# A change to a kernel

A Trainium2 kernel in raw Bass. Each change is traced through the code before it is run; then its result is given, and at the end why.

## The inputs

From the reference program:

~~~python
D_MODEL = 1024
BATCH = 1
SEQ = 2048
DEPTH = 1
DEC_BATCH = 8
DEC_SEQ = 1
PAST_LEN = 16384
PAGE_SIZE = 128
POOL_WIDTH = D_MODEL // 2
POOL_WINDOWS = (2, 4, 8, 16)
N_POOL_GROUPS = len(POOL_WINDOWS)
POOL_GROUP = POOL_WIDTH // N_POOL_GROUPS
POOL_BUF = max(POOL_WINDOWS) - 1
CONV_WIDTH = D_MODEL - POOL_WIDTH
CONV_K = 31
CONV_BUF = CONV_K - 1
D_MIX = POOL_WIDTH + CONV_WIDTH
D_IN = POOL_WIDTH + 2 * CONV_WIDTH
N_EXPERTS = 64
N_EXPERT_GROUPS = 8
TOPK_GROUPS = 4
TOP_K = 8
D_EXPERT = D_MODEL // 4
ROUTED_SCALE = 2.5
EXPERT_BLOCK = 128
EPS = 1e-6
kernel_name = "hybrid_pool_conformer_moe_adaln_step"
_drawn_inputs = setup_inputs
def setup_inputs(seed: int = 0) -> dict:
    key = jax.random.key(seed)
    ks = jax.random.split(key, 32)
    f32 = jnp.float32
    n = lambda k, shape, s: jax.random.normal(k, shape, f32) * s
    D = D_MODEL
    return {
        "x_prompt": n(ks[0], (BATCH, SEQ, D), 1.0),
        "x_sample": n(ks[1], (DEC_BATCH, DEC_SEQ, D), 1.0),
        "state_pool": n(ks[2], (DEPTH, DEC_BATCH, POOL_BUF, POOL_WIDTH), 1.0),
        "state_conv": n(ks[3], (DEPTH, DEC_BATCH, CONV_BUF, CONV_WIDTH), 1.0),
        "c_prompt": n(ks[4], (BATCH, D), 1.0),
        "c_sample": n(ks[5], (DEC_BATCH, D), 1.0),
        "w_ada": n(ks[6], (DEPTH, D, 6 * D), 0.5 * D ** -0.5),
        "b_ada": n(ks[7], (DEPTH, 6 * D), 0.01),
        "g_mix": 1.0 + n(ks[8], (DEPTH, D), 0.1),
        "w_in": n(ks[9], (DEPTH, D, D_IN), D ** -0.5),
        "w_pool": n(ks[10], (DEPTH, N_POOL_GROUPS, POOL_GROUP, POOL_GROUP), POOL_GROUP ** -0.5),
        "pool_scale": 1.0 + n(ks[11], (DEPTH, POOL_WIDTH), 0.1),
        "w_dw": n(ks[12], (DEPTH, CONV_K, CONV_WIDTH), CONV_K ** -0.5),
        "b_dw": n(ks[13], (DEPTH, CONV_WIDTH), 0.01),
        "ln_g": 1.0 + n(ks[14], (DEPTH, CONV_WIDTH), 0.1),
        "ln_b": n(ks[15], (DEPTH, CONV_WIDTH), 0.01),
        "w_out": n(ks[16], (DEPTH, D_MIX, D), D_MIX ** -0.5),
        "g_ffn": 1.0 + n(ks[17], (DEPTH, D), 0.1),
        "w_router": n(ks[18], (DEPTH, D, N_EXPERTS), D ** -0.5),
        "b_router": n(ks[19], (DEPTH, N_EXPERTS), 0.01),
        "w_gate": n(ks[20], (DEPTH, N_EXPERTS, D, D_EXPERT), D ** -0.5),
        "w_up": n(ks[21], (DEPTH, N_EXPERTS, D, D_EXPERT), D ** -0.5),
        "w_down": n(ks[22], (DEPTH, N_EXPERTS, D_EXPERT, D), D_EXPERT ** -0.5),
        "ws_gate": n(ks[23], (DEPTH, D, D_EXPERT), D ** -0.5),
        "ws_up": n(ks[24], (DEPTH, D, D_EXPERT), D ** -0.5),
        "ws_down": n(ks[25], (DEPTH, D_EXPERT, D), D_EXPERT ** -0.5),
        "w_ada_final": n(ks[26], (D, 2 * D), 0.5 * D ** -0.5),
        "b_ada_final": n(ks[27], (2 * D,), 0.01),
        "g_final": 1.0 + n(ks[28], (D,), 0.1),
    }
def setup_inputs(seed=0):
    import zlib
    import numpy as np
    out = dict(_drawn_inputs(seed))
    spreads = {}
    factors = {'b_dw': 7.062, 'ln_b': 23.045, 'b_ada_final': 4.337}
    for name, (base, spread) in spreads.items():
        noise = np.random.default_rng([zlib.crc32(name.encode()), seed]).standard_normal(out[name].shape)
        drawn = base * np.exp(spread * noise) if base else spread * noise
        out[name] = __import__('jax').numpy.asarray(drawn.astype(out[name].dtype))
    for name, factor in factors.items():
        out[name] = (out[name] * factor).astype(out[name].dtype)
    return out
~~~

## The kernel

This version passes the check below. Parts that the changes do not touch are left out, as marked.

~~~python
from contextlib import ExitStack, contextmanager
import concourse.bass as bass
from concourse import mybir
F32 = mybir.dt.float32
F32R = mybir.dt.float32r
BF16 = mybir.dt.bfloat16
I32 = mybir.dt.int32
U32 = mybir.dt.uint32
ACT = mybir.ActivationFunctionType
ALU = mybir.AluOpType
AX = mybir.AxisListType
ds = bass.ds
P = 128
D = 1024
KD = D // P
# ... lines 16 to 19 left out
NC = NS + 1
PW = 512
CH = PW // P
DIN = 3 * PW
ZC = DIN // P
POOLB, CONVB, TAPS = 15, 30, 31
NE, NG, TOPG, TOPK = 64, 8, 4, 8
# ... lines 27 to 31 left out
SUP = 256
TPS = SUP // P
NSUP = SEQ // SUP
NTILE = SEQ // P
# ... lines 36 to 41 left out
MAXB = (T * TOPK) // P + NE
NBT = MAXB + 7
NORD = NE + 1
BEGINS, GOES_ON, FLAGS = 1, 2, 4
UG, UD = KD, KE * D // 512
UW = UG + UD
FB = 4
# ... lines 49 to 55 stand in the diff
        self.base, self.n = 0, 0
    @property
    def now(self):
        return self.base + self.n
    def step(self, k=1):
        self.n += k
        return self.now
# ... lines 63 to 73 left out
class Goal:
# ... lines 75 to 77 left out
    def wait(self, sem):
        self.eng.wait_ge(sem, self.reg)
        self.eng.reg_add(self.reg, self.reg, self.by)
def wait(eng, sem, value):
    if isinstance(value, int) and value <= 0:
        return
    eng.wait_ge(sem, value)
def program(nc, a, const, out):
    ctx = ExitStack()
    def sem(name):
        return ctx.enter_context(nc.semaphore(name))
    def sb(name, shape, dt=F32, stack=ctx):
        return stack.enter_context(nc.sbuf_tensor("b_" + name, shape, dt))
    def dram(name, shape, dt=F32):
        return nc.dram_tensor(name, shape, dt, kind="Internal").ap()
    def bank(name):
        return ctx.enter_context(nc.psum_tensor(name, [P, 512], F32))
    mod_d = dram("mod_d", (NC, 8 * D))
# ... lines 96 to 105 left out
    zbp, zb = pair("zb")
    lyp, (ly, ms) = pair("ly")
    mxp, mx = pair("mx")
    ident = sb("ident", [P, P]); ones = sb("ones", [P, P]); half = sb("half", [P, 1])
    btab = sb("btab", [1, 2, NBT], I32)
    ctab = sb("ctab", [1, NORD], I32)
    win = sb("win", [P, KD, DIN])
    stage = win[:].rearrange("p k n -> p (k n)").rearrange("p (u n) -> p u n", n=512)
    names = """const_in c_in small_in win_in wout_in state_in bc_in zero_st init_st edge_st xres_in x1_st h2_st smod_in
        dve_link pool_link w_ready w_st csig prep_pe prep_act c_ready mod_filled mod_drained mod1_t aff_ready bc_ready
        xt_filled h_filled tp_drained zp_filled zw_filled zl_filled z_drained ly_filled ly_drained
        mix_filled mix_drained lg_filled lg_drained rk_filled rk_drained xsq xms xrs xn_ready lnv lnr
        x1_ready x1_sq x1_ms x1_rs h2_ready a_ready a_taken d_ready conv_link m_ready pairs_ready
        pool_const dve_const sm_x sm_h sm_state sm_y edge_tp edge_ready
        cnt_filled cnt_ready row_in table_in tables_ready w_landed w_hi w_lo scatb gu_filled sg_ready hh_ready
        gx_filled gx_hi gx_lo ht_filled ht_hi ht_lo o_filled o_act o_dve frow_in fsam_in f_sum f_x f_sq f_ms f_rs f_aff f_y""".split()
    S = {n: sem(n) for n in names}
    for n in ("ada_in", "adab_in", "xin_in", "scat"):
        S[n] = [sem(f"{n}0"), sem(f"{n}1")]
# ... lines 125 to 130 stand in the diff
        return sb(name, shape, dt, front)
    tri = f("tri", [P, P])
    poolfix = f("poolfix", [P, CH, 16]); iota64 = f("iota64", [P, NE]); base17 = f("base17", [P, NE])
    thr = f("thr", [NE, EB]); uinc = f("uinc", [NE, NE])
    vecs = f("vecs", [24, P]); vecT = f("vecT", [P, 24]); dwr = f("dwr", [P, PW]); wdw = f("wdw", [P, CH, TAPS])
    router_b = f("router_b", [P, NE]); w_router = f("w_router", [P, KD, NE]); w_pool = f("w_pool", [P, CH, P])
    A1T = f("A1T", [P, KD, NC]); B1T = f("B1T", [P, KD, NC])
    g1b = f("g1b", [P, D]); A2b = f("A2b", [P, D]); B2b = f("B2b", [P, D])
    big = f("big", [P, 2, KD, 512])
    hT = f("hT", [P, KD, SUP])
    av = f("av", [P, CH, SUP]); a_buf = f("a_buf", [P, CH, CONVB + SUP]); u_buf = f("u_buf", [P, CH, POOLB + SUP])
    y = f("y", [P, CH, SUP]); dd = f("dd", [P, CH, SUP]); mixP = f("mixP", [P, CH, SUP]); mixC = f("mixC", [P, TPS, CH, P])
    sgt = f("sgt", [P, 2, SUP]); vv = f("vv", [P, 2, SUP]); pa = f("pa", [P, 2, POOLB + SUP])
    xin = [f("xin0", [P, D]), f("xin1", [P, D])]; xres = f("xres", [P, D]); x1b = f("x1b", [P, D]); h2 = f("h2", [P, D])
    h2T = f("h2T", [P, KD, P]); yn = f("yn", [P, PW]); junk = f("junk", [P, D], BF16)
    st = f("st", [P, 16]); bn6 = f("bn6", [P, 6]); bn2 = f("bn2", [P, 2])
    sg_r = f("sg_r", [P, TPS, NE]); sel = f("sel", [P, TPS, NE]); m8 = f("m8", [P, TPS * NG, 8])
    gsc = f("gsc", [P, TPS, NG + TOPG]); gm = f("gm", [P, TPS, 8]); grep = f("grep", [P, TPS, NG + TOPG])
    pen = f("pen", [P, TPS, NG]); rep = f("rep", [P, TPS, NE]); Mt = f("Mt", [P, TPS, NE]); Macc = f("Macc", [P, NE])
    prod = f("prod", [P, NS * TAPS]); wts = f("wts", [P, TPS, 1 + NE]); wsum = f("wsum", [P, 2, TPS])
    ri = f("ri", [P, 3, TPS, NE], I32); dst = f("dst", [P, TPS, NE]); dk = f("dk", [P, TPS, TOPK])
    rows = f("rows", [P, TPS, TOPK], I32); tokid = f("tokid", [P, TPS], I32)
# ... lines 153 to 161 stand in the diff
    late = ExitStack()
    full_c = sb("full_c", [P, CH, NS, TAPS], F32, late); full_p = sb("full_p", [P, CH, NS, POOLB + 1], F32, late)
    strow = [dwr, sb("strow1", [P, PW], F32, late), sb("strow2", [P, PW], F32, late)]
    xs = sb("xs", [NS, D], F32, late)
# ... lines 166 to 174 stand in the diff
    lt = g("lt", [P, NCOL], I32)
    xg = [g(f"xg{i}", [P, HW]) for i in range(NX)]
    xh = g("xh", [P, KD, P], F32R); xl = g("xl", [P, KD, P], F32R)
    sgx = [g("sgx0", [P, DE]), g("sgx1", [P, DE])]; hh = g("hh", [P, DE]); hth = g("hth", [P, KE, P], F32R); htl = g("htl", [P, KE, P], F32R)
    ob = [g(f"ob{i}", [P, D]) for i in range(NX)]
    gidx = [g(f"gidx{i}", [P, 1], I32) for i in range(NX)]; sidx = [g(f"sidx{i}", [P, 1], I32) for i in range(NX)]
    heavy = ExitStack()
    wh = sb("wh", [P, 2 * UW, 512], F32R, heavy)
    wl = sb("wl", [P, 2 * UW, 512], F32R, heavy)
    heavy.close()
    fin = ExitStack()
    sb("shared_wh", [P, UW, 512], F32, fin)
    fa = [sb(f"fa{i}", [P, D], F32, fin) for i in range(FB)]; fy = [sb(f"fy{i}", [P, D], F32, fin) for i in range(2)]
    sb("shared_wl", [P, UW, 512], F32, fin)
    fy += [sb(f"fy{i}", [P, D], F32, fin) for i in range(2, FB)]
    g2s, Bfs, Afs = (sb(n, [NS, D], F32, fin) for n in ("g2s", "Bfs", "Afs"))
    fjunk = sb("fjunk", [P, D], BF16, fin); fst = sb("fst", [P, 3, NTILE + 1], F32, fin)
# ... lines 192 to 200 left out
    ada_cols = [(w_ada, a["b_ada"], n * 512) for n in range(12)] + [(w_fin, b_fin, n * 512) for n in range(4)]
    mod_row = lambda m, r0, r1: mod_d[r0:r1, m * D:(m + 1) * D]
# ... lines 203 to 210 left out
    def _(sp):
# ... lines 212 to 215 left out
        sp.dma_start(c9[NS:NC, :], a["c_prompt"]).then_inc(S["c_in"], 16)
        for i, name in enumerate(("b_dw", "ln_g", "ln_b", "pool_scale")):
# ... lines 218 to 220 left out
        sp.dma_start(router_b[:], a["b_router"].to_broadcast([P, NE])).then_inc(S["small_in"], 16)
        sp.dma_start(w_router[:], a["w_router"][0].rearrange("(k p) n -> p k n", p=P)).then_inc(S["small_in"], 16)
        sp.dma_start(w_pool[:], a["w_pool"][0].rearrange("g c d -> c g d")).then_inc(S["small_in"], 16)
        def load_x(s, j):
            sp.dma_start(xin[j][:], x_p[ds(s * SUP + j * P, P), :]).then_inc(S["xin_in"][j], 16)
# ... lines 226 to 228 left out
                load_x(s, j)
        shared = [a["ws_gate"][0], a["ws_up"][0], a["ws_down"][0]]
        stage_gu = stage.rearrange("p (s u) (g n) -> p s u g n", s=2, g=2)
        stage_d = stage.rearrange("p (s u) n -> p s (u n)", s=2)[:, :, UG * 512:]
        def load_w(set_, gate, up, down):
            sp.dma_start(stage_gu[:, set_, 0:UG, 0, :], gate.rearrange("(k p) n -> p k n", p=P)).then_inc(S["w_landed"], 16)
            sp.dma_start(stage_gu[:, set_, 0:UG, 1, :], up.rearrange("(k p) n -> p k n", p=P)).then_inc(S["w_landed"], 16)
# ... lines 236 to 242 stand in the diff
            sp.dma_start(big[:, n % 2, :, :], w[:, :, c0:c0 + 512]).then_inc(S["ada_in"][n % 2], 16)
            if n >= 2:
                sp.wait_ge(S["mod_drained"], n - 1)
            sp.dma_start(mbias[:, n % 2, :], b[0:1, c0:c0 + 512].to_broadcast([NC, 512])).then_inc(S["adab_in"][n % 2], 16)
            if n >= 2:
                sp.dma_start(mod_d[:, (n - 2) * 512:(n - 1) * 512], mrow[:, (n - 2) % 4, :]).then_inc(S["modrow_st"][(n - 2) % 4], 16)
            if n == 1:
                load_x(0, 0)
                load_x(0, 1)
            if 4 <= n < 4 + KD:
                sp.dma_start(win[:, n - 4, :], a["w_in"][0, (n - 4) * P:(n - 3) * P, :]).then_inc(S["win_in"], 16)
            if n == 8:
                reload_x(1)
            if n == 5:
                sp.wait_ge(S["pool_const"], 4)
                sp.dma_start(hf_d[T:T + P, 0:D], x1b[:]).then_inc(S["zero_st"], 16)
                sp.dma_start(hf_d[T:T + P, D:HW], x1b[:, 0:HW - D]).then_inc(S["zero_st"], 16)
                lists = list_d.rearrange("(p c) w -> p (c w)", p=P)
# ... lines 261 to 274 stand in the diff
        sp.dma_start(h2[:], a["g_ffn"].to_broadcast([P, D])).then_inc(S["bc_in"], 16)
        sp.dma_start(acc_d.rearrange("(t p) n -> p t n", p=P),
                     x1b[:, :].unsqueeze(1).to_broadcast([P, TROWS // P, D])).then_inc(S["zero_st"], 16)
        sp.wait_ge(S["init_st"], 32)
        sp.wait_ge(S["mod1_t"], 1)
        sp.dma_start(xs[:], x_s).then_inc(S["state_in"], 16)
        sp.dma_start(strow[0][0:NS * POOLB, :], a["state_pool"][0].rearrange("b t c -> (b t) c")).then_inc(S["state_in"], 16)
# ... lines 282 to 316 left out
        sp.wait_ge(S["w_landed"], 48)
        load_w(1, *expert(1))
        step(NSUP, False, True)
        sp.wait_ge(S["xt_filled"], 2 * NTILE)
        sp.dma_start(biota, const["biota"]).then_inc(S["row_in"], 16)
        sp.dma_start(xin[1][0:NS, :], a["g_ffn"].to_broadcast([NS, D])).then_inc(S["xin_in"][1], 16)
        sp.wait_ge(S["h2_ready"], NTILE)
# ... lines 324 to 329 stand in the diff
        sp.dma_start(out[3][0, 0], edge[0:CONVB, 1, :]).then_inc(S["edge_st"], 16)
        sp.dma_start(out[4][0, :, POOLB - 1, :], edge[0:NS, 2, :]).then_inc(S["edge_st"], 16)
# ... lines 332 to 342 stand in the diff
            load_w(set_, *weights)
        sp.wait_ge(S["tables_ready"], 1)
        next_w(2, 0, expert(2))
        with sp.Fori(0, (NORD - 5) // 2) as q:
            next_w(2 * q + 3, 1, expert(2 * q + 3))
            next_w(2 * q + 4, 0, expert(2 * q + 4))
        next_w(NE - 1, 1, expert(NE - 1))
        next_w(NE, 0, shared)
        def rows_of(i):
            return P if i < NTILE else NS
        def load_hf(i):
            sp.dma_start(hx[i % FB], hf_d[ds(i * P, P), 0:D]).then_inc(S["hx_in"][i % FB], 16)
        def load_acc(i):
            nt = rows_of(i)
            sp.dma_start(fa[i % FB][0:nt, :], acc_d[ds(i * P, nt), :]).then_inc(S["fa_in"][i % FB], 16)
        def load_x1(i):
# ... lines 359 to 364 stand in the diff
        load_hf(2)
        load_hf(3)
        sp.wait_ge(S["w_lo"], UW * NORD)
        load_hf(4)
        load_hf(5)
        for i in range(FB):
            load_x1(i)
# ... lines 372 to 391 left out
    def _(pool):
# ... lines 393 to 412 left out
        def diff(s, g_, first, post):
# ... lines 414 to 417 left out
            for lev in range(g_ + 1):
                sh_ = 1 << lev
                o = pa[:, lev % 2, 0:n - sh_]
                chain(G.tensor_tensor(o, cur[:, sh_:n], cur[:, 0:n - sh_], ALU.add))
                cur, n = pa[:, lev % 2, :], n - sh_
            mean = pa[:, (g_ + 1) % 2, 0:SUP]
# ... lines 424 to 428 left out
            chain(G.tensor_tensor(dd[:, g_, :], mean, u_buf[:, g_, POOLB:POOLB + SUP], ALU.subtract))
            G.tensor_copy(u_buf[:, g_, 0:POOLB], u_buf[:, g_, SUP:SUP + POOLB]).then_inc(S["d_ready"], 1)
        def amul(s, j, post):
# ... lines 432 to 435 left out
            G.tensor_tensor(av[:, j, :], sgt[:, j % 2, :], vv[:, j % 2, :], ALU.mult).then_inc(S["a_ready"], 1)
# ... lines 437 to 486 left out
        power(st[:, 6:7], st[:, 7:8], S["lnv"], lt_i.now + 1, S["lnr"], NS)
        scatter(NSUP - 2)
        x1_power(lt_i.now, NS)
        scatter(NSUP - 1)
        scatter(NSUP, 1, NS)
        pool.wait_ge(S["scat"][0], 16 * TOPK * (NSUP + 1))
        pool.wait_ge(S["scat"][1], 16 * TOPK * NSUP)
        def gather(b, j):
            G.indirect_dma_start(xg[j][:], None, hf_d, bass.IndirectOffsetOnAxis(ap=gidx[j][:, 0:1], axis=0)).then_inc(S["gath"][j], 16)
        front_stored(pool)
        pool.wait_ge(S["tables_ready"], 1)
        pool.wait_ge(S["table_in"], 16)
        def ids(b, dst_):
            col = pool.value_load(btab[0:1, 0, ds(b, 1)], min_val=0, max_val=PADCOL)
            G.tensor_copy(dst_[:], lt[:, ds(col, 1)]).then_inc(S["pool_link"], 1)
            linked.wait(S["pool_link"])
        for b in range(NX):
            ids(b, gidx[b])
            gather(b, b)
# ... lines 506 to 510 left out
        def turn(q, half):
            for h in range(2):
# ... lines 513 to 522 left out
                G.indirect_dma_start(acc_d, bass.IndirectOffsetOnAxis(ap=sidx[i][:, 0:1], axis=0),
                                     ob[i][:], None, compute_op=ALU.add).then_inc(S["scatb"], 16)
# ... lines 525 to 533 left out
        for i in range(NTILE + 1):
# ... lines 535 to 538 left out
            G.tensor_tensor(fy[i % FB][0:nt, :], fa[i % FB][0:nt, :], B, ALU.add).then_inc(S["f_y"], 1)
    @block.scalar
    def _(act):
# ... lines 542 to 546 left out
        A.copy(cT[:].rearrange("p k c -> p (k c)"), ly[:, 0:KD * NC]).then_inc(S["prep_act"], 1)
# ... lines 548 to 556 left out
        def x_square(j, count):
            act.wait_ge(S["xin_in"][j], 16 * count)
            square(xin[j], st[:, j:j + 1], S["xsq"])
        def xt_drain(j):
            n = xt.now
            for h in range(2):
                act.wait_ge(S["xt_filled"], 2 * n + h + 1)
                for kk in range(4):
                    k = 4 * h + kk
                    last = A.activation(hT[:, k, j * P:(j + 1) * P], tp[h][:, kk * P:(kk + 1) * P], ACT.Identity,
                                        scale=A1T[:, k, NS:NC], bias=B1T[:, k, NS:NC])
                last.then_inc(S["tp_drained"], 1)
            xt.step(); tpu.step()
        def pool_drain(nt=SUP):
            for g_ in range(CH):
                act.wait_ge(S["zp_filled"], zp.step())
                A.activation(mixP[:, g_, 0:nt], zb[z.n % 2][:, 0:nt], ACT.Copy, scale=vecT[:, 12 + g_:13 + g_]).then_inc(S["z_drained"], 1)
                z.step()
        def win_drain(s, first, part):
            for g_ in range(CH if part == 0 else 0):
# ... lines 577 to 579 left out
                A.copy(u_buf[:, g_, POOLB:POOLB + SUP], zb[z.n % 2][:, 0:SUP]).then_inc(S["z_drained"], 1)
                z.step()
            for j in ((0,) if part == 0 else (1, 2, 3)):
# ... lines 583 to 585 left out
                A.activation(sgt[:, j % 2, :], zb[z.n % 2][:, 0:SUP], ACT.Sigmoid).then_inc(S["z_drained"], 1)
                z.step()
                act.wait_ge(S["zw_filled"], wn.step())
                A.copy(vv[:, j % 2, :], zb[z.n % 2][:, 0:SUP]).then_inc(S["z_drained"], 1)
                z.step()
        def ln_drain(j, nt=P):
            act.wait_ge(S["zl_filled"], ti.now + j + 1)
            for c in range(CH):
                last = A.activation(mixC[:, j, c, 0:nt], zb[z.n % 2][:, c * P:c * P + nt], ACT.Silu,
# ... lines 595 to 658 left out
        zv = zb[z.n % 2][:, 0:ZC * NS].rearrange("p (c t) -> p c t", c=ZC)
# ... lines 660 to 663 left out
        for i in range(3):
            act.wait_ge(S["edge_tp"], i + 1)
            src = zb[z.n % 2][:].rearrange("p (c r) -> p c r", c=CH)
# ... lines 667 to 681 left out
        for i, n in enumerate((POOLB, CONVB, NS, NS)):
            act.wait_ge(S["edge_tp"], 4 + i)
            A.copy(edge[0:n, i, :], zb[z.n % 2][0:n, :]).then_inc(S["edge_ready"], 1)
# ... lines 685 to 689 left out
        def silu(b, j):
            act.wait_ge(S["gu_filled"], b + 1)
            A.activation(sgx[j][:], zb[j][:, 0:DE], ACT.Silu).then_inc(S["sg_ready"], 1)
# ... lines 693 to 698 left out
            A.copy(hth[:].rearrange("p k t -> p (k t)"), ly[:, 0:DE]).then_inc(S["ht_hi"], 1)
        def word_of(b):
            return act.value_load(btab[0:1, 1, ds(b, 1)], min_val=0, max_val=WORDS - 1)
        def next_buffer(word):
            return ((word >> 2 & 1)) * -1 + 1
        def round_w(sn, units):
            for u in units:
# ... lines 706 to 711 stand in the diff
        round_w(0, range(UG, UW))
        silu(0, 0)
        gx(1)
        act.wait_ge(S["w_landed"], 96)
        round_w(1, range(UG))
        ht(0)
        round_w(1, range(UG, UW))
        def turn(q, half):
            for h in range(2):
# ... lines 721 to 730 left out
                A.copy(ob[i][:, 0:512], mx[0][:]).then_inc(S["o_act"], 1)
# ... lines 732 to 758 left out
    def _(dve):
        V = nc.vector
# ... lines 761 to 771 left out
        dve.wait_ge(S["c_in"], 32)
        V.tensor_tensor(c9[:], c9[:], cs9[:], ALU.mult).then_inc(S["c_ready"], 1)
        def mod_drain(n):
            dve.wait_ge(S["mod_filled"], n + 1)
            dve.wait_ge(S["adab_in"][n % 2], 16 * (n // 2 + 1))
            if n >= 4:
                dve.wait_ge(S["modrow_st"][n % 4], 16 * (n // 4))
# ... lines 779 to 784 stand in the diff
        dve.wait_ge(S["prep_act"], 2)
        V.tensor_copy(B1T[:].rearrange("p k c -> p (k c)"), tp[0][:, 0:KD * NC]).then_inc(S["aff_ready"], 1)
        for k in range(KD):
            last = V.tensor_scalar(A1T[:, k, :], tp[0][:, (KD + k) * NC:(KD + k + 1) * NC], 1.0, vecT[:, 16 + k:17 + k], ALU.add, ALU.mult)
        last.then_inc(S["aff_ready"], 1)
        def xn_ms(j, nt=P):
            dve.wait_ge(S["xsq"], xt.now + 1)
            V.tensor_scalar(st[0:nt, 2 + j:3 + j], st[0:nt, j:j + 1], 1.0 / D, EPS, ALU.mult, ALU.add).then_inc(S["xms"], 1)
            xt.step()
        def xn(j, n, nt=P):
            dve.wait_ge(S["xrs"], n)
            V.tensor_scalar(xin[j][0:nt, :], xin[j][0:nt, :], st[0:nt, 4 + j:5 + j], None, ALU.mult).then_inc(S["xn_ready"], 1)
        def take(p, first):
# ... lines 798 to 800 left out
            V.tensor_copy(a_buf[:, :, CONVB:CONVB + SUP], av[:]).then_inc(S["a_taken"], 1)
        def conv(p, first, prev):
            dve.wait_ge(S["a_taken"], p + 1)
            if not first:
                dve.wait_ge(S["ly_filled"], ti.now)
                dve.wait_ge(S["mix_drained"], 2 * ti.now)
            for n in range(2):
                for k in range(TAPS):
# ... lines 809 to 812 left out
                    for c in (2 * n, 2 * n + 1):
                        win_, sum_ = a_buf[:, c, k:k + SUP], mx[n][:, (c % 2) * SUP:(c % 2 + 1) * SUP]
                        if k == 0:
                            ins = V.tensor_scalar(sum_, win_, wdw[:, c, 0:1], vecT[:, c:c + 1], ALU.mult, ALU.add)
                        else:
                            dve.wait_ge(S["conv_link"], cv.now - 1)
                            o = y[:, c, :] if k == TAPS - 1 else sum_
                            ins = V.scalar_tensor_tensor(o, win_, wdw[:, c, k:k + 1], sum_, ALU.mult, ALU.add)
                        ins.then_inc(S["conv_link"], 1)
                        cv.step()
        def norm(i, nt=P):
# ... lines 824 to 826 left out
            V.tensor_scalar(st[0:nt, 6:7], bn2[0:nt, 1:2], EPS, None, ALU.add).then_inc(S["lnv"], 1)
            dve.wait_ge(S["lnr"], i + 1)
            V.tensor_scalar(yn[0:nt, :], ly[0:nt, :], bn2[0:nt, 0:1], st[0:nt, 7:8], ALU.subtract, ALU.mult).then_inc(S["ly_drained"], 1)
        def residual(i, first, nt=P):
            if not first:
                dve.wait_ge(S["x1_st"], 16 * i)
            for n in range(2):
                dve.wait_ge(S["mix_filled"], 2 * i + n + 1)
                V.tensor_tensor(x1b[0:nt, n * 512:(n + 1) * 512], mx[n][0:nt, :], g1b[0:nt, n * 512:(n + 1) * 512],
                                ALU.mult).then_inc(S["mix_drained"], 1)
            dve.wait_ge(S["mix_drained"], 2 * i + 2)
            dve.wait_ge(S["xres_in"], 16 * i + 16)
            V.tensor_tensor(x1b[0:nt, :], x1b[0:nt, :], xres[0:nt, :], ALU.add).then_inc(S["x1_ready"], 1)
        def mixer_ms(i, nt=P):
            dve.wait_ge(S["x1_sq"], i + 1)
            V.tensor_scalar(st[0:nt, 9:10], st[0:nt, 8:9], 1.0 / D, EPS, ALU.mult, ALU.add).then_inc(S["x1_ms"], 1)
        def mixer_in(i, first, nt=P):
# ... lines 844 to 848 left out
            V.tensor_tensor(h2[0:nt, :], h2[0:nt, :], B2b[0:nt, :], ALU.add).then_inc(S["h2_ready"], 1)
        def route(lg, group, tiles=TPS, nt=P):
# ... lines 851 to 853 left out
            chain(V.tensor_tensor(sel[n, w], sg_r[n, w], router_b[n].unsqueeze(1).to_broadcast([nt, tiles, NE]), ALU.add))
# ... lines 855 to 858 left out
            chain(V.tensor_tensor(gsc[n, w, 0:NG], m8_[:, :, :, 0], m8_[:, :, :, 1], ALU.add))
# ... lines 860 to 867 left out
            chain(V.tensor_tensor(sel8, sel8, pen_.unsqueeze(2).to_broadcast([nt, tiles * NG, 8]), ALU.add))
# ... lines 869 to 877 left out
            chain(V.tensor_reduce(wsum[n, 0, w], rep[n, w], AX.X, ALU.add))
# ... lines 879 to 883 left out
        def slots(group, tiles=TPS, nt=P):
# ... lines 885 to 887 left out
            for t in range(tiles):
                chain(V.tensor_tensor(Macc[n, :], Macc[n, :], Mt[n, t], ALU.add))
# ... lines 890 to 892 left out
            chain(V.scalar_tensor_tensor(dst[n, w], ri[n, 1, w], float(NCOL), ri[n, 2, w], ALU.mult, ALU.add))
            chain(V.tensor_tensor(dst[n, w], dst[n, w], base17[n, :].unsqueeze(1).to_broadcast([nt, tiles, NE]), ALU.add))
# ... lines 895 to 899 left out
            chain(V.tensor_scalar(tokid[:], tokid[:], float(SUP), None, ALU.add))
# ... lines 901 to 931 left out
            residual(i, False)
            mixer_ms(i)
            mixer_in(i, False)
        def bcast(gain, nt=P, sem_=None):
            dve.wait_ge(S["bc_in"], 64)
            chain(V.scalar_tensor_tensor(A2b[0:nt, :], A2b[0:nt, :], 1.0, gain[0:nt, :], ALU.add, ALU.mult))
        for j in range(TPS):
# ... lines 939 to 945 stand in the diff
        dve.wait_ge(S["prep_act"], 3)
        dve.wait_ge(S["pool_const"], 7)
        for r in range(2):
            for j in range(TPS):
                xn_ms(j)
            for j in range(TPS):
                xn(j, xt.now - 1 + j)
# ... lines 953 to 965 left out
        V.tensor_tensor(hT[:, :, 0:NS], xsT[:], B1T[:, :, 0:NS], ALU.add).then_inc(S["sm_h"], 1)
# ... lines 967 to 974 left out
        for c in range(CH):
            w = 2 << c
            pc = prod[:].rearrange("p (b t) -> p b t", b=NS)
            chain(V.tensor_tensor(pc, full_c[:, c], wdw[:, c, :].unsqueeze(1).to_broadcast([P, NS, TAPS]), ALU.mult))
            chain(V.tensor_reduce(ysm[:, c, :], pc, AX.X, ALU.add))
            chain(V.tensor_scalar(ysm[:, c, :], ysm[:, c, :], vecT[:, c:c + 1], None, ALU.add))
            chain(V.tensor_reduce(dsm[:, c, :], full_p[:, c, :, 16 - w:16], AX.X, ALU.add))
# ... lines 982 to 987 left out
        chain(V.scalar_tensor_tensor(A2b[0:NS, :], A2b[0:NS, :], 1.0, xin[1][0:NS, :], ALU.add, ALU.mult))
# ... lines 989 to 998 left out
        chain(V.tensor_scalar(nbt[:], thr[:], cnt[:, 0:1], None, ALU.is_lt))
        V.tensor_reduce(nb[:], nbt[:], AX.X, ALU.add).then_inc(S["cnt_ready"], 1)
        dve.wait_ge(S["cnt_filled"], 2)
        chain(V.tensor_copy(ccum[:], ms[0:NE, 0:1]))
        V.memset(ctab[0:1, 0:1], 0)
        chain(V.tensor_copy(ctab[0:1, 1:NORD], ms[0:1, NE:2 * NE]))
        dve.wait_ge(S["row_in"], 16)
# ... lines 1006 to 1015 stand in the diff
        chain(V.tensor_copy(s_, zb[0][0:1, 0:NBT]))
        V.tensor_scalar(t3, e_, float(NE), par, ALU.is_ge, ALU.mult)
        chain(V.scalar_tensor_tensor(t2, e_, float(LB), cb, ALU.mult, ALU.add))
        chain(V.tensor_tensor(t2, t2, s_, ALU.subtract))
        chain(V.tensor_tensor(t2, t2, t3, ALU.subtract))
        chain(V.tensor_scalar(btab[0:1, 0, :], t2, float(PADCOL), None, ALU.min))
        V.tensor_scalar(t2, e_, float(NE), None, ALU.is_lt)
        chain(V.tensor_tensor(t5[:, 1:NBT], e_[:, 1:NBT], e_[:, 0:NBT - 1], ALU.subtract))
        chain(V.tensor_scalar(t6, t5, -1.0, 1.0, ALU.mult, ALU.add))
        chain(V.tensor_tensor(t4[:, 1:NBT - 1], t6[:, 1:NBT - 1], t5[:, 0:NBT - 2], ALU.mult))
        chain(V.tensor_tensor(t6[:, 1:NBT - 1], t5[:, 1:NBT - 1], t5[:, 2:NBT], ALU.mult))
        chain(V.tensor_tensor(t4[:, 1:NBT - 1], t4[:, 1:NBT - 1], t6[:, 1:NBT - 1], ALU.add))
        chain(V.scalar_tensor_tensor(t4, t4, 2.0, t5, ALU.mult, ALU.add))
        chain(V.tensor_tensor(t4, t4, t2, ALU.mult))
        V.scalar_tensor_tensor(btab[0:1, 1, :], e_, float(FLAGS), t4, ALU.mult, ALU.add).then_inc(S["tables_ready"], 1)
# ... lines 1031 to 1036 left out
        def hidden(b, j, i, word):
            own = (word >> 2)
            dve.wait_ge(S["sg_ready"], b + 1)
            V.scalar_tensor_tensor(hh[:], sgx[j][:], xg[i][:, ds(D + own, 1)], zb[j][:, DE:2 * DE], ALU.mult, ALU.mult).then_inc(S["hh_ready"], 1)
# ... lines 1041 to 1048 left out
        rounded = Goal(dve, "dve_rounded", 2 * UW + 1, 1)
        def rest_w(sn, units):
            for u in units:
                if isinstance(sn, int):
                    dve.wait_ge(S["w_hi"], UW * sn + u + 1)
                else:
                    rounded.wait(S["w_hi"])
# ... lines 1056 to 1061 stand in the diff
        hidden(0, 0, 0, word_of(0))
        gx(1)
        rest_w(1, range(UG))
        ht(0)
        rest_w(1, range(UG, UW))
        def turn(q, half):
            for h in range(2):
# ... lines 1069 to 1078 left out
                V.tensor_copy(ob[i][:, 512:1024], mx[1][:]).then_inc(S["o_dve"], 1)
# ... lines 1080 to 1090 left out
        def f_hidden(i):
            dve.wait_ge(S["ht_filled"], first + i)
            dve.wait_ge(S["sg_ready"], first + (i + 1))
            V.tensor_tensor(hh[:], sgx[i % 2][:], zb[i % 2][:, DE:2 * DE], ALU.mult).then_inc(S["hh_ready"], 1)
        def summed(i):
# ... lines 1096 to 1098 left out
            for h in range(2):
                half_ = slice(h * 512, (h + 1) * 512)
                last = V.tensor_tensor(fa[i % FB][0:nt, half_], mx[h][0:nt, :], fa[i % FB][0:nt, half_], ALU.add)
            last.then_inc(S["f_sum"], 1)
        def gated(i):
# ... lines 1104 to 1107 left out
            V.tensor_tensor(fa[i % FB][0:nt, :], fa[i % FB][0:nt, :], fl[i % FB][0:nt, :], ALU.add).then_inc(S["f_x"], 1)
        def mean(i):
            nt = P if i < NTILE else NS
            dve.wait_ge(S["f_sq"], i + 1)
            V.tensor_scalar(fst[0:nt, 1, i:i + 1], fst[0:nt, 0, i:i + 1], 1.0 / D, EPS, ALU.mult, ALU.add).then_inc(S["f_ms"], 1)
# ... lines 1113 to 1117 left out
        for t in range(EB):
# ... lines 1119 to 1122 left out
            if t == 0:
                dve.wait_ge(S["frow_in"], 64)
                chain(V.scalar_tensor_tensor(Afb, Afb, 1.0, gfb, ALU.add, ALU.mult))
            if t == 1:
                dve.wait_ge(S["fsam_in"], 48)
                chain(V.scalar_tensor_tensor(Afs[:], Afs[:], 1.0, gfb[0:NS, :], ALU.add, ALU.mult))
# ... lines 1129 to 1139 left out
    def _(pe):
        M = nc.tensor
        tpu, z, xt, ti, kd = Tally(), Tally(), Tally(), Tally(), Tally()
        pe.wait_ge(S["const_in"], 128)
        pe.wait_ge(S["c_ready"], 1)
        for k in range(KD):
            last = M.transpose(ly[:, k * NC:(k + 1) * NC], c9[:, k * P:(k + 1) * P], ident[0:NC, 0:NC])
        last.then_inc(S["prep_pe"], 1)
        pe.wait_ge(S["small_in"], 144)
        M.transpose(ms[:, 0:24], vecs[:], ident[0:24, 0:24])
        for c in range(CH):
# ... lines 1151 to 1161 stand in the diff
            for h in range(2):
                wait(pe, S["tp_drained"], 2 * u + h - 1)
                for kk in range(4):
                    k = 4 * h + kk
                    last = M.transpose(tp[h][:, kk * P:kk * P + nt], src[0:nt, k * P:(k + 1) * P], ident[0:nt, 0:nt])
                last.then_inc(done, 1)
            tpu.step()
# ... lines 1169 to 1171 left out
        def zbank():
            wait(pe, S["z_drained"], z.now - 1)
            b = zb[z.n % 2]
            z.step()
            return b
        def pool_mm(p, src, nt):
            for g_ in range(CH):
                b = zbank()
                M.matmul(b[:, 0:nt], w_pool[:, g_, :], src[:, g_, 0:nt], start=True, stop=True).then_inc(S["zp_filled"], 1)
        def w_in_mm(part):
            order = list(range(CH)) + [c for j in range(CH) for c in (2 * CH + j, CH + j)]
            for m in order[:CH + 2] if part == 0 else order[CH + 2:]:
                b = zbank()
                for k in range(KD):
                    last = M.matmul(b[:, 0:SUP], win[:, k, m * P:(m + 1) * P], hT[:, k, :], start=(k == 0), stop=(k == KD - 1))
                last.then_inc(S["zw_filled"], 1)
        def y_T(i, src, c0, nt=P):
            wait(pe, S["ly_drained"], i)
            for c in range(CH):
                last = M.transpose(ly[0:nt, c * P:(c + 1) * P], src[:, c, c0:c0 + nt], ident[:])
            last.then_inc(S["ly_filled"], 1)
        def yn_T(i, nt=P):
            pe.wait_ge(S["ly_drained"], i + 1)
            b = zbank()
            for c in range(CH):
                last = M.transpose(b[:, c * P:c * P + nt], yn[0:nt, c * P:(c + 1) * P], ident[0:nt, 0:nt])
            last.then_inc(S["zl_filled"], 1)
        def w_out_pool(i, j, n, zn, nt=P):
            pe.wait_ge(S["z_drained"], zn)
            wait(pe, S["mix_drained"], 2 * i - 1 + n)
            for k in range(CH):
                M.matmul(mx[n][0:nt, :], mixP[:, k, j * P:j * P + nt], big[:, n, k, :], start=(k == 0), stop=False)
        def w_out_conv(j, n, zn, nt=P):
            pe.wait_ge(S["z_drained"], zn)
            for k in range(CH, KD):
                last = M.matmul(mx[n][0:nt, :], mixC[:, j, k - CH, 0:nt], big[:, n, k, :], start=False, stop=(k == KD - 1))
            last.then_inc(S["mix_filled"], 1)
# ... lines 1209 to 1211 left out
        def logits(i, nt=P):
# ... lines 1213 to 1215 left out
            for k in range(KD):
                last = M.matmul(ms[0:nt, 0:NE], h2T[:, k, 0:nt], w_router[:, k, :], start=(k == 0), stop=(k == KD - 1))
            last.then_inc(S["lg_filled"], 1)
        def ranks(lg, tiles=TPS, nt=P):
# ... lines 1220 to 1223 left out
            for t in range(tiles):
                o = ms[0:nt, (1 + t) * NE:(2 + t) * NE]
                M.matmul(o, ones[:, 0:nt], Macc[:], start=True, stop=False)
                for before in range(t):
                    M.matmul(o, ones[0:nt, 0:nt], Mt[0:nt, before], start=False, stop=False)
                last = M.matmul(o, tri[0:nt, 0:nt], Mt[0:nt, t], start=False, stop=True)
            last.then_inc(S["rk_filled"], 1)
            kd.step()
        def step(s, has_in, has_next, has_post, has_late):
            i, z_pool = ti.now, z.now + CH
            if has_post:
                pe.wait_ge(S["d_ready"], CH * s)
                pool_mm(s - 1, dd, SUP)
# ... lines 1237 to 1244 left out
            if has_next:
                xT_(xin[0])
# ... lines 1247 to 1251 left out
            if has_next:
                xT_(xin[1])
# ... lines 1254 to 1272 left out
        for n in range(4):
            mod(n)
        pe.wait_ge(S["mod_drained"], 4)
        for m in range(2):
            for k in range(KD):
                src = mrow[:, 2 * m + k // 4, (k % 4) * P:(k % 4 + 1) * P]
                last = M.transpose(tp[0][:, (m * KD + k) * NC:(m * KD + k + 1) * NC], src, ident[0:NC, 0:NC])
        last.then_inc(S["mod1_t"], 1)
# ... lines 1281 to 1289 stand in the diff
        step(1, True, True, True, False)
        step(2, True, True, True, True)
        with rolled(pe, NSUP - 4, {tpu: 2 * TPS, z: CH + ZC + TPS, xt: TPS, ti: TPS, kd: 1}) as i:
            step(i + 3, True, True, True, True)
        step(NSUP - 1, True, False, True, True)
        xT_(xs, NS)
        pe.wait_ge(S["sm_h"], 1)
        b = zbank()
        for m in range(ZC):
            for k in range(KD):
                last = M.matmul(b[:, m * NS:(m + 1) * NS], win[:, k, m * P:(m + 1) * P], hT[:, k, 0:NS], start=(k == 0), stop=(k == KD - 1))
        last.then_inc(S["zw_filled"], 1)
        pe.wait_ge(S["state_in"], 64)
        for i, nr in enumerate((NS * POOLB, 4 * CONVB, 4 * CONVB)):
            b = zbank()
            for c in range(CH):
                last = M.transpose(b[:, c * P:c * P + nr], strow[i][0:nr, c * P:(c + 1) * P], ident[0:nr, 0:nr])
# ... lines 1307 to 1320 left out
        for i, (t, c0, n) in enumerate(edges):
# ... lines 1322 to 1325 left out
            b = zb[z.n % 2]
            z.step()
            for c in range(CH):
                last = M.transpose(b[0:n, c * P:(c + 1) * P], t[:, c, c0:c0 + n], ident[:])
            last.then_inc(S["edge_tp"], 1)
        pe.wait_ge(S["edge_ready"], 4)
        ranks(NTILE)
# ... lines 1333 to 1338 stand in the diff
        M.matmul(ms[0:NE, 0:1], uinc[:], nb[:], start=True, stop=True)
        M.matmul(ms[0:1, NE:2 * NE], nb[:], uinc[:], start=True, stop=True).then_inc(S["cnt_filled"], 1)
# ... lines 1341 to 1346 stand in the diff
            terms = [t for (xh_, xl_), (wh_, wl_) in pairs_ for t in ((xh_, wh_), (xh_, wl_), (xl_, wh_))]
            for n, (lhs, rhs) in enumerate(terms):
                last = M.matmul(o, lhs, rhs, start=(first and n == 0), stop=(final and n == len(terms) - 1))
            return last
        def unit(sl, u):
            return [t[:, ds(sl * UW + u, 1), :].rearrange("p s n -> p (s n)") for t in (wh, wl)]
        def gx(b, j, n, landed=S["gath"], src=xg):
            pe.wait_ge(landed[j], n)
            for h in range(2):
                wait(pe, S["gx_lo"], 2 * b + h - 1)
                for kk in range(4):
                    k = 4 * h + kk
                    last = M.transpose(tp[h][:, kk * P:(kk + 1) * P], src[j][:, k * P:(k + 1) * P], ident[:])
# ... lines 1360 to 1363 left out
        def gate_up(b, j, sl, o):
# ... lines 1365 to 1367 left out
            for h in range(2):
                if h == 1:
                    pe.wait_ge(S["w_lo"], o * UW + UG)
                ks = range(h * KD // 2, (h + 1) * KD // 2)
                last = split_mm(zb[j][:], [((xh[:, k, :], xl[:, k, :]), unit(sl, k)) for k in ks], h == 0, h == 1)
            last.then_inc(S["gu_filled"], 1)
        def down(b, sl, o, summed=0):
# ... lines 1375 to 1381 left out
            for n in range(2):
                last = split_mm(mx[n][:], [((hth[:, k, :], htl[:, k, :]), unit(sl, UG + 2 * k + n)) for k in range(KE)])
            last.then_inc(S["o_filled"], 1)
        def ht(b):
            pe.wait_ge(S["hh_ready"], b + 1)
            for k in range(KE):
                last = M.transpose(ly[:, k * P:(k + 1) * P], hh[:, k * P:(k + 1) * P], ident[:])
# ... lines 1389 to 1393 left out
        gate_up(1, 1, 0, 0)
        def turn(q, half):
            for h in range(2):
                b, j, i = 4 * q + 2 * half + 1 + h, (1 + h) % 2, (2 * half + 2 + h) % NX
                sl_d, o_d = place_of(b - 1)
                sl_g, o_g = place_of(b + 1)
                gx(b + 1, i, 16 * q + 16 * (1 + half))
# ... lines 1401 to 1406 stand in the diff
            with pe.If(4 * q + 4 < nblk):
                turn(q + 1, 0)
            with pe.If(4 * q + 6 < nblk):
                turn(q + 1, 1)
        turns = (nblk + 1) // 2
        first = turns * 2
        for t in range(EB):
# ... lines 1414 to 1427 left out
def constants():
# ... lines 1429 to 1432 left out
    b = np.arange(NBT)
    return {
# ... lines 1435 to 1442 left out
        "biota": np.ascontiguousarray(np.broadcast_to(b.astype(f), (NE, NBT))),
    }
def kernel(**inputs):
# ... lines 1446 to 1456 left out
    out = [nc.dram_tensor(f"out_{i}", s, F32, kind="ExternalOutput").ap() for i, s in enumerate(_OUTS)]
# ... lines 1458 to 1460 left out
~~~

## The check

Each version is built for the chip and then run in the instruction-level simulator with its race detector on. The run must end, and the outputs must be finite and agree with the reference within bounds. A version can fail by a data race, a semaphore race, a deadlock, NaN or inf, wrong values, a read of memory that it has not written, or a refusal by the build. The simulator fills memory that was never written with NaN and refuses most reads of bytes that still belong to an earlier tile.

## Change 1, to the kernel above

~~~diff
--- before.py
+++ after.py
@@ -49,7 +49,7 @@
 NX = 4
 WORDS = FLAGS * NE + 1
 NTURN = (MAXB - 1) // 4
-SBLK = 16
+SBLK, FBLK = 16, 13
 CREP = NE * LB // 16
 class Tally:
     def __init__(self):
@@ -125,6 +125,8 @@
     S["gath"] = [sem(f"gath{i}") for i in range(NX)]
     for n in ("fa_in", "fl_in", "hx_in", "fin_st"):
         S[n] = [sem(f"{n}{i}") for i in range(FB)]
+    for n in ("lada_in", "lbias_in"):
+        S[n] = [sem(f"{n}{i}") for i in range(SBLK - FBLK)]
     S["modrow_st"] = [sem(f"modrow_st{i}") for i in range(4)]
     front = ExitStack()
     def f(name, shape, dt=F32):
@@ -153,9 +155,9 @@
     usm = f("usm", [P, CH, NS]); asm = f("asm", [P, CH, NS]); gsm = f("gsm", [P, CH, NS])
     ysm = f("ysm", [P, CH, NS]); dsm = f("dsm", [P, CH, NS]); xsT = f("xsT", [P, KD, NS])
     cnt = f("cnt", [NE, 1]); nb = f("nb", [NE, 1]); ccum = f("ccum", [NE, 1]); nbt = f("nbt", [NE, EB])
+    cT = f("cT", [P, KD, NC])
     early = ExitStack()
     c9, cs9 = (t[0:NC].rearrange("p c t -> p (c t)") for t in (dd, y))
-    cT = sb("cT", [P, KD, NC], F32, early)
     mrow = sb("mrow", [NC, 4, 512], F32, early); mbias = sb("mbias", [NC, 2, 512], F32, early)
     lpad = sb("lpad", [P, CREP], I32, early); lsh = sb("lsh", [P, EB + 1], I32, early)
     early.close()
@@ -166,9 +168,12 @@
     edge = hT[:].rearrange("p k t -> p (k t)").rearrange("p (o c) -> p o c", o=4)
     late.close()
     front.close()
-    by_x, by_w = xin[0][:], big[:].rearrange("p h k n -> p (h k n)")
+    by_x, by_a, by_y = xin[0][:], av[:].rearrange("p c t -> p (c t)"), y[:].rearrange("p c t -> p (c t)")
+    lrow = [t[0:NC].rearrange("p c t -> p (c t)")[:, h * 512:(h + 1) * 512] for t, h in ((mixP, 0), (mixP, 1), (dd, 0))]
+    lbias = [t[0:NC].rearrange("p o t -> p (o t)")[:, 0:512] for t in (sgt, vv, pa)]
     biota = by_x[0:NE, 0:NBT]; par = by_x[0:1, NBT:NBT + 1]; pari = by_x[0:1, NBT + 1:NBT + 2].bitcast(I32)
-    tabf = by_w[0:1, 0:7 * NBT].rearrange("p (r b) -> p r b", r=7); amat = by_w[0:NE, 7 * NBT:8 * NBT]
+    tabf = [t[0:1, r * NBT:(r + 1) * NBT] for t, n in ((by_a, 5), (by_y, 2)) for r in range(n)]
+    amat = by_y[0:NE, 2 * NBT:3 * NBT]
     moe = ExitStack()
     def g(name, shape, dt=F32):
         return sb(name, shape, dt, moe)
@@ -236,7 +241,14 @@
             sp.dma_start(stage_d[:, set_].rearrange("p (k n) -> p k n", k=KE), down.rearrange("(k p) n -> p k n", p=P)).then_inc(S["w_landed"], 16)
         def expert(e):
             return [a[n][0].rearrange("e d n -> (e d) n")[ds(e * r, r), :] for n, r in (("w_gate", D), ("w_up", D), ("w_down", DE))]
-        for n in range(SBLK):
+        def last_mod(n):
+            w, b, c0 = ada_cols[n]
+            sp.dma_start(big[:, n % 2, :, :], w[:, :, c0:c0 + 512]).then_inc(S["lada_in"][n - FBLK], 16)
+            sp.dma_start(lbias[n - FBLK], b[0:1, c0:c0 + 512].to_broadcast([NC, 512])).then_inc(S["lbias_in"][n - FBLK], 16)
+        def last_row(n):
+            sp.wait_ge(S["mod_drained"], n + 1)
+            sp.dma_start(mod_d[:, n * 512:(n + 1) * 512], lrow[n - FBLK]).then_inc(S["modrow_st"][n % 4], 16)
+        for n in range(FBLK):
             w, b, c0 = ada_cols[n]
             if n >= 2:
                 sp.wait_ge(S["mod_filled"], n - 1)
@@ -261,14 +273,14 @@
                 sp.dma_start(lists[:, 0:SHCOL].rearrange("p (r c) -> p r c", r=16),
                              lpad[:].unsqueeze(1).to_broadcast([P, 16, CREP])).then_inc(S["init_st"], 16)
                 sp.dma_start(lists[:, SHCOL:NCOL], lsh[:]).then_inc(S["init_st"], 16)
-        for n in (SBLK - 2, SBLK - 1):
+        for n in (FBLK - 2, FBLK - 1):
             sp.wait_ge(S["mod_drained"], n + 1)
             sp.dma_start(mod_d[:, n * 512:(n + 1) * 512], mrow[:, n % 4, :]).then_inc(S["modrow_st"][n % 4], 16)
-        sp.wait_ge(S["mod_filled"], SBLK)
+        sp.wait_ge(S["mod_filled"], FBLK)
         for n in range(2):
             sp.dma_start(big[:, n, :, :], a["w_out"][0].rearrange("(k p) n -> p k n", p=P)[:, :, n * 512:(n + 1) * 512]).then_inc(S["wout_in"], 16)
-        for q in S["modrow_st"]:
-            sp.wait_ge(q, 4 * SBLK)
+        for i, q in enumerate(S["modrow_st"]):
+            sp.wait_ge(q, 16 * len(range(i, FBLK, 4)))
         sp.dma_start(g1b[:], mod_row(MOD_G1, NS, NC).to_broadcast([P, D])).then_inc(S["bc_in"], 16)
         sp.dma_start(B2b[:], mod_row(MOD_SH2, NS, NC).to_broadcast([P, D])).then_inc(S["bc_in"], 16)
         sp.dma_start(A2b[:], mod_row(MOD_SC2, NS, NC).to_broadcast([P, D])).then_inc(S["bc_in"], 16)
@@ -324,6 +336,9 @@
         for m, t in ((MOD_G1, g1b), (MOD_SH2, B2b), (MOD_SC2, A2b)):
             sp.dma_start(t[0:NS, :], mod_row(m, 0, NS)).then_inc(S["smod_in"], 16)
         tile_io(x_s, NS, NSUP - 1)
+        sp.wait_ge(S["mix_filled"], 2 * NTILE + 2)
+        last_mod(FBLK)
+        last_mod(FBLK + 1)
         weights_io(NSUP, 1, NS)
         sp.wait_ge(S["edge_ready"], 4)
         sp.dma_start(out[2][0, 0], edge[0:POOLB, 0, :]).then_inc(S["edge_st"], 16)
@@ -332,11 +347,15 @@
         sp.dma_start(out[5][0, :, CONVB - 1, :], edge[0:NS, 3, :]).then_inc(S["edge_st"], 16)
         front_stored(sp)
         sp.wait_ge(S["zero_st"], 48)
+        sp.wait_ge(S["mod_filled"], FBLK + 1)
+        last_mod(FBLK + 2)
         sp.wait_ge(S["scat"][0], 16 * TOPK * (NSUP + 1))
         sp.wait_ge(S["scat"][1], 16 * TOPK * NSUP)
         sp.wait_ge(S["cnt_ready"], 1)
         sp.wait_ge(S["cnt_filled"], 2)
         sp.dma_start(lt[:], list_d.rearrange("(p c) w -> p (c w)", p=P)).then_inc(S["table_in"], 16)
+        for n in range(FBLK, SBLK):
+            last_row(n)
         def next_w(n, set_, weights):
             sp.wait_ge(S["w_lo"], UW * (n - 1))
             sp.wait_ge(S["w_landed"], 48 * n)
@@ -359,6 +378,8 @@
             nt = rows_of(i)
             sp.dma_start(fl[i % FB][0:nt, :], x1_d[ds(i * P, nt), :]).then_inc(S["fl_in"][i % FB], 16)
         sp.wait_ge(S["w_lo"], UW * NE)
+        for q in S["modrow_st"]:
+            sp.wait_ge(q, 4 * SBLK)
         for m, t in ((MOD_G2, g2b), (MOD_SHF, Bfb), (MOD_SCF, Afb)):
             sp.dma_start(t, mod_row(m, NS, NC).to_broadcast([P, D])).then_inc(S["frow_in"], 16)
         sp.dma_start(gfb, a["g_final"].rearrange("(o n) -> o n", o=1).to_broadcast([P, D])).then_inc(S["frow_in"], 16)
@@ -706,6 +727,8 @@
                 A.copy(wh[:, ds(sn * UW + u, 1), :], stage[:, ds(sn * UW + u, 1), :]).then_inc(S["w_hi"], 1)
         landed = Goal(act, "act_landed", 3 * 48, 48)
         front_stored(act)
+        for q in S["modrow_st"]:
+            act.wait_ge(q, 4 * SBLK)
         act.wait_ge(S["w_landed"], 48)
         round_w(0, range(UG))
         gx(0)
@@ -779,6 +802,10 @@
                 if n < 8:
                     dve.wait_ge(S["mod1_t"], 1)
             V.tensor_tensor(mrow[:, n % 4, :], zb[n % 2][0:NC, :], mbias[:, n % 2, :], ALU.add).then_inc(S["mod_drained"], 1)
+        def last_drain(n):
+            dve.wait_ge(S["mod_filled"], n + 1)
+            dve.wait_ge(S["lbias_in"][n - FBLK], 16)
+            V.tensor_tensor(lrow[n - FBLK], mx[n % 2][0:NC, :], lbias[n - FBLK], ALU.add).then_inc(S["mod_drained"], 1)
         for n in range(4):
             mod_drain(n)
         dve.wait_ge(S["mod1_t"], 1)
@@ -939,7 +966,7 @@
             xn_ms(j)
         for j in range(TPS):
             xn(j, j + 1)
-        for n in range(4, SBLK):
+        for n in range(4, FBLK):
             mod_drain(n)
         dve.wait_ge(S["const_in"], 128)
         dve.wait_ge(S["small_in"], 144)
@@ -1006,10 +1033,12 @@
         V.tensor_scalar(amat[:], biota[:], ccum[:, 0:1], None, ALU.is_ge).then_inc(S["cnt_ready"], 1)
         chain(V.tensor_single_scalar(pari, ctab[0:1, NE:NE + 1], 1, ALU.bitwise_and))
         V.tensor_copy(par, pari)
+        last_drain(FBLK)
+        last_drain(FBLK + 1)
         dve.wait_ge(S["cnt_filled"], 3)
-        e_, s_, cb = tabf[0:1, 0, :], tabf[0:1, 1, :], biota[0:1, :]
-        t2, t3, t4 = tabf[0:1, 2, :], tabf[0:1, 3, :], tabf[0:1, 4, :]
-        t5, t6 = tabf[0:1, 5, :], tabf[0:1, 6, :]
+        e_, s_, cb = tabf[0], tabf[1], biota[0:1, :]
+        t2, t3, t4 = tabf[2], tabf[3], tabf[4]
+        t5, t6 = tabf[5], tabf[6]
         V.tensor_copy(e_, ms[0:1, 0:NBT])
         V.memset(t4, 0.0)
         V.memset(t5, 0.0)
@@ -1056,6 +1085,7 @@
                 at = ds(sn * UW + u, 1)
                 V.tensor_tensor(wl[:, at, :], stage[:, at, :], wh[:, at, :].bitcast(F32), ALU.subtract).then_inc(S["w_lo"], 1)
         front_stored(dve)
+        last_drain(FBLK + 2)
         rest_w(0, range(UG))
         gx(0)
         rest_w(0, range(UG, UW))
@@ -1151,11 +1181,12 @@
             last = M.transpose(ms[:, 32 + c * TAPS:32 + (c + 1) * TAPS], dwr[0:TAPS, c * P:(c + 1) * P], ident[0:TAPS, 0:TAPS])
         last.then_inc(S["prep_pe"], 1)
         def mod(n):
-            pe.wait_ge(S["ada_in"][n % 2], 16 * (n // 2 + 1))
+            pe.wait_ge(S["ada_in"][n % 2] if n < FBLK else S["lada_in"][n - FBLK], 16 * (n // 2 + 1) if n < FBLK else 16)
             if n >= 2:
                 pe.wait_ge(S["mod_drained"], n - 1)
+            o = zb[n % 2] if n < FBLK else mx[n % 2]
             for k in range(KD):
-                last = M.matmul(zb[n % 2][0:NC, :], cT[:, k, :], big[:, n % 2, k, :], start=(k == 0), stop=(k == KD - 1))
+                last = M.matmul(o[0:NC, :], cT[:, k, :], big[:, n % 2, k, :], start=(k == 0), stop=(k == KD - 1))
             last.then_inc(S["mod_filled"], 1)
         def rows_T(src, nt, done):
             u = tpu.now
@@ -1281,9 +1312,9 @@
         pe.wait_ge(S["aff_ready"], 2)
         for j in range(TPS):
             xT_(xin[j])
-        for n in range(4, SBLK):
+        for n in range(4, FBLK):
             mod(n)
-        pe.wait_ge(S["mod_drained"], SBLK)
+        pe.wait_ge(S["mod_drained"], FBLK)
         pe.wait_ge(S["win_in"], 16 * KD)
         step(0, True, True, False, False)
         pe.wait_ge(S["wout_in"], 32)
@@ -1333,6 +1364,9 @@
         h_T(NTILE, NS)
         logits(NTILE, NS)
         ranks(NTILE + 1, 1, NS)
+        pe.wait_ge(S["mix_drained"], 2 * NTILE + 2)
+        mod(FBLK)
+        mod(FBLK + 1)
         pe.wait_ge(S["pairs_ready"], NSUP + 1)
         M.matmul(ms[0:NE, 0:1], Macc[:], ones[:, 0:1], start=True, stop=True).then_inc(S["cnt_filled"], 1)
         pe.wait_ge(S["cnt_ready"], 1)
@@ -1341,6 +1375,8 @@
         pe.wait_ge(S["cnt_ready"], 2)
         M.matmul(ms[0:1, 0:NBT], ones[0:NE, 0:1], amat[:], start=True, stop=True)
         M.matmul(zb[0][0:1, 0:NBT], nb[:], amat[:], start=True, stop=True).then_inc(S["cnt_filled"], 1)
+        pe.wait_ge(S["mod_drained"], SBLK - 1)
+        mod(FBLK + 2)
         pe.wait_ge(S["tables_ready"], 1)
         nblk = pe.value_load(ctab[0:1, NE:NE + 1], min_val=NE, max_val=MAXB)
         def split_mm(o, pairs_, first=True, final=True):
@@ -1401,6 +1437,7 @@
                 down(b - 1, sl_d, o_d)
                 ht(b)
                 gate_up(b + 1, 1 - j, sl_g, o_g)
+        pe.wait_ge(S["mod_drained"], SBLK)
         turn(0, 0)
         turn(0, 1)
         with pe.Fori(0, NTURN) as q:
~~~

### Trace

1. The diff in order.
- Constants: `SBLK, FBLK = 16, 13`.
- Semaphores: three `lada_in` and three `lbias_in`.
- `cT` moves from `early` to the tail of `front`.
- `tabf` and `amat` move from `big` to `av` and `y`. New `lrow` views lie in `mixP` and `dd`, new `lbias` views in `sgt`, `vv`, `pa`.
- SP: `last_mod` and `last_row` are added, the front loop stops at 13, and the `modrow_st` thresholds change. Columns 13 and 14 load after the sample mixer, 15 after `mod_filled >= 14`. The rows are stored after the `lt` load, and the final modulation reads wait for them.
- ACT waits for all `modrow_st` before `round_w`.
- DVE: `last_drain` 13 and 14 before the tables, 15 after `front_stored`.
- PE: `mod(13)`, `mod(14)` before the counts, `mod(15)` before `tables_ready`, outputs in `mx`. A `mod_drained >= 16` wait precedes the turns.
- Pool: no line altered.

2. Early loop counts. Rows 0..12 put 4 increments on `modrow_st0` and 3 on the others. `16 * len(range(i, 13, 4))` gives 64, 48, 48, 48. Rows 11 and 12 are stored after the loop, as n=12 stored row 10. After 13, 14, 15 every queue reads 64, equal to `4 * SBLK`. Every count agrees.

3. Does anything need columns 13..15 early? Each modulation takes two columns, so 13 to 15 belong to the last two modulations, the `w_fin` part. These are read under `frow_in` and `fsam_in`, after the new SP waits. Earlier broadcasts use block modulations from `w_ada`, columns 0..11. No early consumer appears.

4. `last_mod(13)` writes `big[:, 1]`, `last_mod(14)` writes `big[:, 0]`. SP first waits `mix_filled >= 2*NTILE+2`, so both w_out halves have been read. Column 15 reuses half 1 after `mod_filled >= 14`, meaning `mod(13)` completed. The loads into `big` are ordered after its old readers.

5. PSUM. `mod(13)` uses `mx[1]`, `mod(14)` `mx[0]`, `mod(15)` `mx[1]`. PE waits `mix_drained >= 34` before the first, and `mod_drained >= 15` before the third, so row 13 has been drained. The first `down` waits behind `mod_drained >= 16`. No bank meets two engines there. `zb[0]` with the table row is not touched by the deferred matmuls.

6. Tables. With T = 2056, MAXB = 16448//128 + 64 = 192 and NBT = 199. Five rows take 995 of the 1024 floats of `av`; two rows and `amat` take 597 of `y`. `lrow` views are 9 x 512 within 1024 floats, and `lbias` within 512, 512 and 2*271. All fit and are disjoint. `av` and `y` had their last reads before the final mix.

7. Cycle check. `mod(15)` needs `mod_drained >= 15`, from `last_drain(14)`, which DVE reaches before `cnt_filled >= 3`. `last_drain(15)` needs `mod_filled >= 16` and its bias row, and `last_row(15)` follows it. Nothing there waits on the turns, so no cycle appears.

8. Who else writes these bytes? `moe` starts where `front` started. Is anything from `moe` written while `big` is still live? SHCOL = NE*LB; EB=17 suggests LB = 18, giving NCOL = 1152+18 = 1170. The defining lines are left out. `own` reaches 64, so HW is taken as 1024+65 = 1089.

9. Front offsets without padding: `tri` to `vecT` 2212, `dwr` 4260, `wdw` 4756, then `router_b`, `w_router`, `w_pool`, `A1T`, `B1T` to 9684, then three 4096-byte tiles to 21972. `big` is 21972..54740, half 1 starting at 38356.
Moe offsets: `lt` to 4680, four `xg` to 22104, `xh` and `xl` to 30296, `sgx`, `hh`, `hth`, `htl` to 35416, four `ob` to 51800. So `gidx` starts at 51800 and `sidx` follows. `xg` ends just inside half 0 of `big`, while `gidx` lies more than 2 KiB inside half 1, in its k=6 row. Padding to 32 bytes shifts it to 51936 against 38400..54784, still inside.

10. Which readers use those bytes late? `mod(15)` reads `big[:, n % 2, k, :]` with n%2 = 1, and `last_mod(15)` writes the same half by DMA. Pool executes `front_stored(pool)`, waits `tables_ready >= 1` and `table_in >= 16`, then `G.tensor_copy(dst_[:], lt[:, ds(col, 1)])` writes `gidx[0..3]`.

11. Does `tables_ready` imply that `mod(15)` is done? DVE raises it after `cnt_filled >= 3`. PE raises that count on the `zb[0]` matmul, before issuing `mod(15)`, and DVE's table chain never waits for `mod_filled >= 16`. Does `table_in` imply it? SP issues column 15 before `lt`, but the Trainium skill's DMA page says two DMAs are not ordered by their queue; only the completion semaphore orders them. In any case `table_in` shows nothing of PE's reads in `mod(15)`. Neither wait closes it.

12. `front_stored` has its body left out and is unchanged. PE, ACT and DVE get separate new waits for the deferred rows: ACT on `modrow_st`, DVE through `last_drain(15)`, PE on `mod_drained`. Pool gets none. Those waits protect `xh`, `xl`, `wh`, `wl`, `hh`, and later `ob`, but not `gidx`.

13. Consequence: Pool's write of `gidx` is unordered against PE's read of the k=6 weights.

14. Forecast. The gap does not depend on timing, so a race detector should meet it at the first `ids`. Damage to values is only possible on some schedules. The doubt is the left-out sizes and the body of `front_stored`. A data race is expected first.

Verdict before the run: it fails with a data race (chance of passing: 15 in 100).

### Result

The version read memory that it had not written, or went out of bounds.

~~~text
RuntimeError: Attempt to read data for sbuf tensor b_big (id: 30) accessed memory that's potentially conflicting with
  - b_gidx0 (line 90, 
~~~

## Trying a fix

Steps 9 to 13 found it: `b_big` is the tensor read by `mod(15)`, and `b_gidx0` is `gidx[0]`, written by `ids` inside half 1. The message is cut after line 90, the shared `sb` helper. Pool must wait until column 15's matmuls finish.

~~~diff
--- before.py
+++ after.py
@@ -518,4 +518,5 @@
         pool.wait_ge(S["tables_ready"], 1)
         pool.wait_ge(S["table_in"], 16)
+        pool.wait_ge(S["mod_filled"], SBLK)
         def ids(b, dst_):
             col = pool.value_load(btab[0:1, 0, ds(b, 1)], min_val=0, max_val=PADCOL)
~~~

The sixteenth `mod_filled` increment follows the last read of `big`, and PE issued those reads only after `lada_in`, so the wait covers both matmul and weight DMA. It adds no cycle: `mod(15)` needs SP's load and DVE's fourteenth and fifteenth rows, none of which waits for Pool's gathers. The remaining doubt is a second overlap behind left-out lines, chiefly among the relocated table scratch, `mixP`, `dd` and `wh`. Chance of passing: 82 in 100.

The patched version passed the check.

The run confirms that one Pool wait closes the fault; the patched version was not run on a chip. It cures: `ids` now follows the sixteenth `mod_filled`, and all three columns stay deferred. Pool gives up overlapping its first `ids` and gathers with `mod(15)`. Moving `mod(15)` ahead of the matmul that raises `cnt_filled` to 3 would be another place, at the price of delaying the tables.

## Why change 1 failed

The deciding rule is the simulator's refusal of a read of bytes that conflict with another tensor. It comes from the message, while the missing wait shows in the code. Before the change every `mod` ran in the front loop, and PE's last w_out reads of `big` preceded its `cnt_filled` increments, so `tables_ready` covered Pool's write.

A chip could be harmed too (not run): the Trainium skill's overview says that engines run in parallel and synchronize only through semaphores.

The trace in hindsight. Steps 8 to 13 reached the real cause, and the passing run of the patched version bears them out. The miss is in step 14, "a race detector should meet it at the first `ids`". It assumed without checking that the race detector would report first. The check's own text says that the simulator "refuses most reads of bytes that still belong to an earlier tile", and this fault joins two differently named tensors on the same bytes. A late read of `big` was therefore an open way to fail, and step 14 did not weigh it against the race.

The offsets in step 9 recount correctly on its stated sizes, as do the semaphore totals in step 2.

To carry over. When work on an old buffer is deferred past the point where an overlapping later allocation comes into use, check that each engine that writes the later tiles is ordered, by its own wait or through a chain of waits, after the last old reads and writes of those bytes. If an unordered overlap joins two named tensors, weigh the simulator's tile-ownership refusal beside the race report.
